# A change to a kernel

A Trainium2 kernel in raw Bass. Each change is traced through the code before it is run; then its result is given, and at the end why.

## The inputs

From the reference program:

~~~python
D_MODEL = 1024
BATCH = 1
SEQ = 512
DEPTH = 2
CTX_LEN = 256
GRID_W = 64
D_MIX = D_MODEL
ML_HEADS = 4
ML_DV = D_MIX // (2 * ML_HEADS)
ML_DK = ML_DV // 2
ML_CHUNK = 64
CONV_W = 5
NA_HEADS = 8
NA_DH = (D_MIX - ML_HEADS * ML_DV) // NA_HEADS
NA_WIN_H = 8
NA_WIN_W = 16
NA_QB = 16
NA_BAND_W = 2 * NA_WIN_W
ROPE_BASE = 10000.0
PEER_HEADS = 8
PEER_NKEYS = 128
PEER_EXPERTS = PEER_NKEYS * PEER_NKEYS
PEER_TOPK = 16
PEER_DKEY = 256
PEER_TB = 128
N_MOD = 6
ML_QK_W = 2 * ML_HEADS * ML_DK
ML_V_W = ML_HEADS * ML_DV
ML_G_W = 4 * ML_HEADS
NA_W = NA_HEADS * NA_DH
D_IN = ML_QK_W + 2 * ML_V_W + ML_G_W + 3 * NA_W
DEEPNORM_ALPHA = (2.0 * DEPTH) ** 0.25
DEEPNORM_BETA = (8.0 * DEPTH) ** -0.25
LN_EPS = 1e-5
kernel_name = 'hybrid_mlstm_natten_peer_dit'
_drawn_inputs = setup_inputs
def setup_inputs(seed: int = 0) -> dict:
    key = jax.random.key(seed)
    ks = jax.random.split(key, 20)
    f32 = jnp.float32
    def nrm(k, shape, scale):
        return scale * jax.random.normal(k, shape, f32)
    L = DEPTH
    gate_base = jnp.repeat(jnp.array([0.0, 3.0, 0.0, 3.0], f32), ML_HEADS)
    return {
        'x': nrm(ks[0], (BATCH, SEQ, D_MODEL), 1.0),
        'c': nrm(ks[1], (BATCH, D_MODEL), 1.0),
        'ctx': nrm(ks[2], (BATCH, CTX_LEN, D_MODEL), 1.0),
        'c_ctx': nrm(ks[3], (D_MODEL,), 1.0),
        'ada_w': nrm(ks[4], (L, D_MODEL, N_MOD * D_MODEL), D_MODEL ** -0.5),
        'ada_b': nrm(ks[5], (L, N_MOD * D_MODEL), 0.02),
        'w_in': nrm(ks[6], (L, D_MODEL, D_IN), D_MODEL ** -0.5),
        'b_gate': gate_base + nrm(ks[7], (L, ML_G_W), 0.1),
        'conv_w': nrm(ks[8], (L, CONV_W, ML_QK_W), CONV_W ** -0.5),
        'ml_norm_w': 1.0 + nrm(ks[9], (L, ML_V_W), 0.1),
        'na_rpb': nrm(ks[10], (L, NA_HEADS, 2 * NA_WIN_H - 1, 2 * NA_WIN_W - 1), 0.1),
        'w_out': nrm(ks[11], (L, D_MIX, D_MODEL), DEEPNORM_BETA * D_MIX ** -0.5),
        'ln1_w': 1.0 + nrm(ks[12], (L, D_MODEL), 0.1),
        'ln1_b': nrm(ks[13], (L, D_MODEL), 0.02),
        'peer_wq': nrm(ks[14], (L, D_MODEL, PEER_HEADS * PEER_DKEY), D_MODEL ** -0.5),
        'peer_keys': nrm(ks[15], (L, PEER_HEADS, 2, PEER_NKEYS, PEER_DKEY // 2), (PEER_DKEY // 2) ** -0.5),
        'peer_up': nrm(ks[16], (L, PEER_EXPERTS, D_MODEL), D_MODEL ** -0.5),
        'peer_down': nrm(ks[17], (L, PEER_EXPERTS, D_MODEL), DEEPNORM_BETA),
        'ln2_w': 1.0 + nrm(ks[18], (L, D_MODEL), 0.1),
        'ln2_b': nrm(ks[19], (L, D_MODEL), 0.02),
    }
def setup_inputs(seed=0):
    import zlib
    import numpy as np
    out = dict(_drawn_inputs(seed))
    spreads = {}
    factors = {'na_rpb': 4.967}
    for name, (base, spread) in spreads.items():
        noise = np.random.default_rng([zlib.crc32(name.encode()), seed]).standard_normal(out[name].shape)
        drawn = base * np.exp(spread * noise) if base else spread * noise
        out[name] = jnp.asarray(drawn.astype(out[name].dtype))
    for name, factor in factors.items():
        out[name] = (out[name] * factor).astype(out[name].dtype)
    return out
~~~

## The kernel

This version passes the check below. Parts that the changes do not touch are left out, as marked.

~~~python
from contextlib import ExitStack
import numpy as np
import concourse.bass as bass
from concourse import mybir
F32 = mybir.dt.float32
U32 = mybir.dt.uint32
BF16 = mybir.dt.bfloat16
ALU = mybir.AluOpType
ACT = mybir.ActivationFunctionType
AX = mybir.AxisListType
P = 128
D = 1024
KD = D // P
L = 2
CTX, SEQ = 256, 512
NT, NCT = (CTX + SEQ) // P, CTX // P
T = CTX + SEQ
GRID_W = 64
ROWS = SEQ // GRID_W
MLH, DV, DK = 4, 128, 64
NAH, DH = 8, 64
QB, BAND, WIN = 16, 32, 16
NBAND = GRID_W // QB
BAND_LO = [min(max(b * QB - WIN // 2, 0), GRID_W - BAND) for b in range(NBAND)]
LOC = ROWS * BAND
N_MOD = 6
SH1, SC1, G1, SH2, SC2, G2 = range(N_MOD)
D_IN = 3088
COL_ML, COL_V, COL_O, COL_G, COL_NQ, COL_NK, COL_NV = 0, 512, 1024, 1536, 1552, 2064, 2576
PH, NKEY, TOPK = 8, 128, 16
NEXP = NKEY * NKEY
ALPHA = (2.0 * L) ** 0.25
EPS = 1e-5
LOWEST = -3.0e38
MASKED = -1.0e30
RING = 8
EXP_AT, NORM_AT = 11, 14
LEAD = 2
C_ID, C_ROT, C_TRI, C_IOTA, C_KEEP, C_MASK, C_COS, C_SIN, C_END = 0, 128, 256, 512, 528, 528, 1552, 2064, 2576
def shape_constants():
# ... lines 41 to 51 left out
    for b in range(NBAND):
# ... lines 53 to 56 left out
        c[:, C_MASK + b * LOC:C_MASK + (b + 1) * LOC] = np.tile(np.where(ok, 0.0, MASKED), (1, ROWS))
# ... lines 58 to 64 left out
    def __init__(self, eng, sem, token=None):
        self.eng, self.sem, self.token, self.n = eng, sem, token, 0
    def link(self, ins):
        self.n += 1
        ins.then_inc(self.sem, 1)
        self.eng.wait_ge(self.sem, self.n)
        return ins
    def restart(self):
        self.eng.sem_inc(self.token, 1)
        self.eng.sem_clear(self.sem)
        self.n = 0
# ... lines 76 to 82 left out
    def ml(c):
        out = [("M", c, "x", "a")]
        if q_ctx or c >= 2:
            out.append(("M", c, "c", "a"))
        return out
# ... lines 88 to 102 left out
OFF_F = [sum(6 - m for m in range(i)) * P for i in range(6)]
OFF_B = [0, 5 * P, 11 * P, 12 * P, 14 * P, 17 * P]
N_BLK = 21 * P
def at_f(i, j):
    return OFF_F[i] + (j - i) * P
def at_b(i, j):
    if i < NCT:
        return OFF_B[i] + ((j - NCT) * P if j >= NCT else 4 * P + j * P)
    return OFF_B[i] + (j - NCT) * P
def b_sources(j):
    return list(range(j, NCT)) if j < NCT else [0, 1] + list(range(j, NT))
def tile_spans(l):
    return [(0, 1), (1, 2), (2, NT - 1), (NT - 1, NT)] if l < L - 1 else [(0, NT - NCT - 1), (NT - NCT - 1, NT - NCT)]
def attention_jobs(l):
    return [(b, h) for b in range(NBAND + (NCT if l < L - 1 else 0)) for h in range(NAH)]
SCORE_SLOTS = 3
OUT_BANK = (3, 6)
TURN_LAG, VALUES_LAG, KEEP_LAG = 2, 3, 4
def mlstm_tile_at(n, lag, tiles):
    k = (n - lag) // 2
    return k if (n - lag) % 2 == 0 and 0 <= k < tiles else None
def key_chunks(m, tiles):
    return range(m * 2 * PH // tiles, (m + 1) * 2 * PH // tiles)
BAND_DMAS = NBAND * (P // BAND)
def last_job(jobs, kind):
    return max(n for n, j in enumerate(jobs) if j[0] == kind) + 1
def chunk_end(jobs, c):
    kind, i = "MQK"[c // 4], c % 4
    return max(n for n, j in enumerate(jobs) if j[:2] == (kind, i)) + 1
def ordinals(jobs):
    count, out = {"v": 0, "a": 0}, []
    for j in jobs:
        count[j[3]] += 1
        out.append(count[j[3]])
    return out
def build(nc, xin, cT, consts, ada_w, ada_b, w_in, wg, bg, convw, ml_norm_w, bias, w_out, ln1, wqT, keysT,
          updown, ln2, mod_d, negm_d, out):
    with ExitStack() as ctx:
        def sb(name, shape, dt=F32):
            return ctx.enter_context(nc.sbuf_tensor(name, shape, dt))
        X = sb("X", [P, NT, D])
        CN = sb("CN", [P, C_KEEP])
        modcol = sb("modcol", [P, L, N_MOD * KD, 2])
        sT = sb("sT", [P, KD, 2])
        epsc = sb("epsc", [P, 1])
        ARENA_W = 45900
        arena = sb("arena", [P, ARENA_W])
        ident = CN[:, C_ID:C_ID + P]
        rot = CN[:, C_ROT:C_ROT + P]
        iota = CN[:, C_IOTA:C_IOTA + TOPK]
        class Region:
            def __init__(self, at=0):
                self.at = at
            def __call__(self, *shape):
                n = int(np.prod(shape))
                v = arena[:, self.at:self.at + n]
                self.at += n
                assert self.at <= ARENA_W, self.at
                if len(shape) == 2:
                    return v.rearrange("p (a b) -> p a b", a=shape[0])
                if len(shape) == 3:
                    return v.rearrange("p (a b c) -> p a b c", a=shape[0], b=shape[1])
                return v
# ... lines 166 to 208 left out
        H = r(NT, 512)
# ... lines 210 to 219 left out
        def diagonal(h, i):
            at, step = (wd_at, mixer_top)[h % 2] + at_f(i, i), N_BLK + at_b(i, i) - at_f(i, i)
            return arena[:, at:at + 2 * step].rearrange("p (d n) -> p d n", d=2)[:, :, 0:P]
# ... lines 223 to 237 left out
        u = r(D)
        u_next = r(D)
        uTs = r(KD, P)
        g2r = r(D)
        ln2r = r(2, D)
        junk = r(D)
        prod = junk.bitcast(BF16).rearrange("p (a d) -> p a d", a=2)
        diag = r(2, P)
        zero = r(P)
        idx16 = r(TOPK).bitcast(U32)
        sc = r(2, NKEY)
        cand2 = sc.rearrange("p a b -> p (a b)")
        tv = r(2, TOPK)
        ti = r(2, TOPK).bitcast(U32)
# ... lines 252 to 257 left out
        eidx_all = r((NT + 1) * PH * TOPK).bitcast(U32)
        gate_all = r((NT + 1) * PH * TOPK)
        gsum = r(PH)
        dots = r(TOPK)
        acts = r(TOPK)
        lns2 = r(2, 6)
        mv2 = r(2)
        sd2 = r(2)
        ring = r(RING, 2 * D)
        keys = Region(keys_at)(2 * PH, NKEY)
        assert keys_at + 2 * PH * NKEY <= mixer_top
        r = Region(mixT_end)
        ln1r = r(2, D)
        wq_slots = [r(D)]
        assert r.at <= heads_top
        r = Region(heads_top)
        wo = r(KD, D)
# ... lines 275 to 281 left out
        ps = [ctx.enter_context(nc.psum_tensor(f"ps{i}", [P, 512], F32)) for i in range(8)]
        sems = {}
        def sem(name):
            if name not in sems:
                sems[name] = ctx.enter_context(nc.semaphore(name))
            return sems[name]
        barrier = sem("stage_barrier")
        bar_n = {}
        def meet(e, who):
            bar_n[who] = bar_n.get(who, 0) + 1
            e.drain()
            e.sem_inc(barrier, 1)
            e.wait_ge(barrier, 5 * bar_n[who])
            e.sem_inc(sem("stage_passed"), 1)
        def reset(e, who, scope, ch=None):
            if who == "dve":
                for name, x in sems.items():
                    if name.startswith(scope):
                        ins = e.sem_clear(x)
                ch.link(ins)
            meet(e, who)
# ... lines 303 to 306 left out
        def _(e):
# ... lines 308 to 323 left out
            for l in range(L):
# ... lines 325 to 332 left out
                def load_tok(n):
                    col = (COL_V, COL_O, COL_NV)[n]
                    e.dma_start(wtok[:, n % 2], wv[:, :, col:col + 512]).then_inc(sem(f"L.wtok_loaded{n % 2}"), 16)
# ... lines 336 to 352 left out
                for b in range(NBAND):
                    for q in range(P // BAND):
                        at = (q % 2) * GRID_W + BAND_LO[b]
                        e.dma_start(vband[q * BAND:(q + 1) * BAND, 2 * b:2 * b + 2, :],
                                    vlat[at:at + BAND, q // 2:NT - NCT:2, :]).then_inc(sem("L.bands_placed"), 16)
                meet(e, "sp")
                e.dma_start(nwrow, ml_norm_w[l:l + 1, :].to_broadcast([P, 512])).then_inc(sem("L.nw_loaded"), 16)
# ... lines 360 to 374 left out
                def mod_row(dst, cnd, v, name):
                    e.dma_start(dst, mod_d[l, cnd:cnd + 1, v * D:(v + 1) * D].to_broadcast([P, D])).then_inc(sem(name), 16)
# ... lines 377 to 389 left out
                meet(e, "sp")
                mod_row(g2r, cnd, G2, "L.row2_loaded")
                e.dma_start(ln2r[:].rearrange("p a b -> p (a b)"), ln2[l:l + 1, :].to_broadcast([P, 2 * D])).then_inc(sem("L.row2_loaded"), 16)
                if l < L - 1:
                    e.wait_ge(sem("L.u_ready"), NCT)
                    mod_row(sc2r, 1, SC2, "L.u_rows_changed")
                    mod_row(sh2r, 1, SH2, "L.u_rows_changed")
                    e.wait_ge(sem("L.acc_free"), NCT + 1)
                    mod_row(g2r, 1, G2, "L.g_row_changed")
                if l < L - 1:
                    meet(e, "sp")
                    reset(e, "sp", "L.")
            for t in range(NT - NCT):
                e.wait_ge(sem("L.tile_done"), t + 1)
# ... lines 404 to 406 left out
        def _(e):
# ... lines 408 to 423 left out
            for l in range(L):
# ... lines 425 to 478 left out
                def head_scores(h, i):
                    m, o = h * NT + i, (h % 2) * DK
                    if m >= 2:
                        e.wait_ge(sem("L.w_ready"), m - 1)
                    kk = mlqk[o:o + DK, 2 + h // 2, i * P:(i + 1) * P]
                    mm = e.matmul(ps[m % 2][:], kk, mlqk[o:o + DK, h // 2, CTX:T], start=True, stop=True)
                    if i < NCT and q_ctx:
                        mm = e.matmul(ps[2 + m % 2][:, 0:CTX], kk, mlqk[o:o + DK, h // 2, 0:CTX], start=True, stop=True)
                    mm.then_inc(sem("L.s_ready"), 1)
                def head_sums(h, j):
                    m = h * (NT - t0) + j - t0
                    if j == t0:
                        e.wait_ge(sem("L.w_ready"), (h + 1) * NT)
                    if m >= 2:
                        e.wait_ge(sem("L.h_done"), m - 1)
                    bank = ps[4 + m % 2]
                    for d, src, at in ((0, list(range(j + 1)), at_f), (1, b_sources(j), at_b)):
                        for i in src:
                            mm = e.matmul(bank[:, d * (DV + 1):(d + 1) * (DV + 1)], WD2[h % 2][:, d, at(i, j):at(i, j) + P],
                                          vml[:, i, h, :], start=(i == src[0]), stop=(i == src[-1]))
                    mm.then_inc(sem("L.num_ready"), 1)
# ... lines 500 to 506 left out
                def scores(n):
                    b, h = att[n]
                    if n >= SCORE_SLOTS:
                        e.wait_ge(sem("L.p_exp"), n - SCORE_SLOTS + 1)
                    bank = ps[n % SCORE_SLOTS]
                    o, c = (h % 2) * DH, h // 2
                    q = nq[o:o + DH, c, CTX + b * P:CTX + (b + 1) * P] if b < NBAND else nq[o:o + DH, c, (b - NBAND) * P:(b - NBAND + 1) * P]
                    if b < NBAND:
                        kb = nk[o:o + DH, c, CTX:T].rearrange("p (r w) -> p r w", w=GRID_W)[:, :, BAND_LO[b]:BAND_LO[b] + BAND]
                        e.matmul(bank[:, 0:LOC], q, kb, start=True, stop=True)
                    e.matmul(bank[:, LOC:512], q, nk[o:o + DH, c, 0:CTX], start=True, stop=True).then_inc(sem("L.s_att"), 1)
                def turn(n):
                    e.wait_ge(sem("L.p_ready"), n + 1)
                    if n == 0:
                        e.wait_ge(sem("L.bands_placed"), 16 * BAND_DMAS)
                        e.wait_ge(sem("L.h_done"), MLH * (NT - t0))
                    if n >= 2:
                        e.wait_ge(sem("L.pT_ready"), n - 1)
                    for a in range(0 if att[n][0] < NBAND else 2, 4):
                        mm = e.transpose(ps[4 + n % 2][:, a * P:(a + 1) * P], prob[:, n % SCORE_SLOTS, a * P:(a + 1) * P], ident)
                    mm.then_inc(sem("L.pT_mm"), 1)
                def values(n):
                    b, h = att[n]
                    e.wait_ge(sem("L.pT_ready"), n + 1)
                    if n >= 2:
                        e.wait_ge(sem("L.o_att"), n - 1)
                    first = 0 if b < NBAND else 2
                    for a in range(first, 4):
                        vt = 2 * b + a if a < 2 else 2 * NBAND + a - 2
                        mm = e.matmul(ps[OUT_BANK[n % 2]][:, 0:P], vband[:, vt, (h // 2) * P:(h // 2 + 1) * P],
                                      probT[:, n % 2, a * P:(a + 1) * P], start=(a == first), stop=(a == 3))
                    mm.then_inc(sem("L.o_mm"), 1)
                def turn_mlstm(k):
                    e.wait_ge(sem("L.mlout"), k + 1)
                    if k >= 1:
                        e.wait_ge(sem("L.mlT_evac"), k)
                    for h in range(MLH):
                        mm = e.transpose(ps[7][:, h * P:(h + 1) * P], H[:, t0 + k, h * P:(h + 1) * P], ident)
                    mm.then_inc(sem("L.mlT"), 1)
# ... lines 546 to 557 left out
                for t in range(t0, NT):
# ... lines 559 to 566 left out
                    for c in key_chunks(m, NT - t0):
# ... lines 568 to 570 left out
                        for j in range(2):
# ... lines 572 to 574 left out
                            for k in range(4):
                                mm = e.matmul(ps[4 + n % 4][:, k * P:(k + 1) * P], wq_slots[c % len(wq_slots)][:, (4 * j + k) * P:(4 * j + k + 1) * P],
                                              keys[:, c, :], start=True, stop=True)
                            mm.then_inc(sem("L.wk_mm"), 1)
                meet(e, "pe")
                nt = NT - t0
                def turn_u(t):
                    e.wait_ge(sem("L.u_ready"), t + 1)
                    for k in range(KD):
                        mm = e.transpose(ps[4 + k // 4][:, (k % 4) * P:(k % 4 + 1) * P], u_next[:, k * P:(k + 1) * P], ident)
                    mm.then_inc(sem("L.uT_mm"), 1)
                def key_scores(unit, h, lead):
                    if lead < 2 or unit >= 1:
                        e.wait_ge(sem("L.route_read"), unit + 2 - lead)
                    bank = ps[2 + (unit % 2 if lead == 2 else 0)]
                    for k in range(KD):
                        mm = e.matmul(bank[:, 0:2 * NKEY], uTs[:, k, :], wk_flat[:, bass.ds(h * (2 * NKEY) + k * (2 * PH * NKEY), 2 * NKEY)],
                                      start=(k == 0), stop=(k == KD - 1))
                    mm.then_inc(sem("L.key_mm"), 1)
                def weigh(n, k):
                    e.wait_ge(sem("L.diag_ready"), n + (k + 1))
                    for hf in range(2):
                        mm = e.matmul(ps[hf][:], diag[:, k % 2, :], ring[:, k % RING, D + hf * 512:D + (hf + 1) * 512],
                                      start=False, stop=False, skip_group_check=True)
                    mm.then_inc(sem("L.slot_done"), 1)
                def tile(t, more):
                    e.wait_ge(sem("L.acc_free"), t + 1)
                    for hf in range(2):
                        e.matmul(ps[hf][:], zero, ln2r[:, 0, 0:512], start=True, stop=False, skip_group_check=True)
                    if more:
                        turn_u(t + 1)
                    with e.Fori(0, PH - LEAD) as h:
                        key_scores(t * PH + h + LEAD, h + LEAD, 1)
                        for k in range(TOPK):
                            weigh(t * (PH * TOPK) + h * TOPK, k)
                    if more:
                        e.wait_ge(sem("L.uT_ready"), t + 2)
                        e.sem_inc(sem("pe_token"), 1)
                    with e.Fori(0, LEAD) as h:
                        if more:
                            key_scores(t * PH + h + PH, h, 1)
                        for k in range(TOPK):
                            weigh(t * (PH * TOPK) + h * TOPK + (PH - LEAD) * TOPK, k)
                    for hf in range(2):
                        mm = e.matmul(ps[hf][:], zero, ln2r[:, 0, 0:512], start=False, stop=True, skip_group_check=True)
                    mm.then_inc(sem("L.acc_ready"), 1)
                turn_u(0)
                e.wait_ge(sem("L.uT_ready"), 1)
                for h in range(LEAD):
                    key_scores(h, h, 2)
                e.wait_ge(sem("L.row2_loaded"), 32)
# ... lines 626 to 636 left out
        def _(e):
# ... lines 638 to 641 left out
            for l in range(L):
# ... lines 643 to 646 left out
                def silu(c):
                    e.wait_ge(sem("L.conv_done"), c + 1)
                    if c >= 2:
                        e.wait_ge(sem("L.rope_done"), c - 1)
                    if q_ctx or c >= 2:
                        e.activation(mlqk[:, c, 0:CTX], cvs[:, c % 2, 0:CTX], ACT.Silu).then_inc(sem("L.silu_ctx"), 1)
                    e.activation(ysil[:, c % 2, :], cvs[:, c % 2, 260:772], ACT.Silu).then_inc(sem("L.silu_done"), 1)
# ... lines 654 to 730 left out
                for n in range(len(att) + TURN_LAG):
# ... lines 732 to 740 left out
                    if n >= TURN_LAG:
# ... lines 742 to 744 left out
                        if m >= 2:
                            e.wait_ge(sem("L.o_mm"), m - 1)
                        e.activation(probT[:, m % 2, a0:512], ps[4 + m % 2][:, a0:512], ACT.Copy).then_inc(sem("L.pT_ready"), 1)
                    k = mlstm_tile_at(n, 5, NT - t0)
                    if k is not None:
                        t = t0 + k
                        e.wait_ge(sem("L.mlT"), k + 1)
                        e.activation(mixT[:, 0:MLH, t * P:(t + 1) * P], ps[7][:, :].rearrange("p (h t) -> p h t", h=MLH), ACT.Copy).then_inc(sem("L.mlT_evac"), 1)
                meet(e, "act")
                for t in range(t0, NT):
                    e.wait_ge(sem("L.var1"), t - t0 + 1)
                    e.activation(sd[:, 0:1], mv[:, 1:2], ACT.Sqrt, bias=epsc[:, 0:1]).then_inc(sem("L.sd1"), 1)
                    for c in key_chunks(t - t0, NT - t0):
                        for j in range(2):
                            n = 2 * c + j
                            e.wait_ge(sem("L.wk_mm"), n + 1)
                            e.activation(wk[:, 4 * j:4 * j + 4, c * NKEY:(c + 1) * NKEY], ps[4 + n % 4][:, :].rearrange("p (k n) -> p k n", k=4), ACT.Copy).then_inc(sem("L.wk_evac"), 1)
                meet(e, "act")
                nt = NT - t0
                def keep_uT(t):
                    e.wait_ge(sem("L.uT_mm"), t + 1)
                    e.sem_inc(sem("act_token"), 1)
                    e.wait_ge(sem("L.key_mm"), t * PH)
                    e.sem_inc(sem("act_token"), 1)
                    for j in range(2):
                        ins = e.activation(uTs[:, 4 * j:4 * j + 4, :], ps[4 + j][:, :].rearrange("p (k n) -> p k n", k=4), ACT.Copy)
                    ins.then_inc(sem("L.uT_ready"), 1)
                def gate_exp(un):
                    e.wait_ge(sem("L.route_done"), un + 1)
                    e.sem_inc(sem("act_token"), 1)
                    e.activation(gate_all[:, bass.ds(un * TOPK, TOPK)], gate_all[:, bass.ds(un * TOPK, TOPK)], ACT.Exp).then_inc(sem("L.gexp"), 1)
                def unit(un, route):
                    for k in range(TOPK):
                        e.wait_ge(sem("L.dot_done"), un * TOPK + (k + 1))
                        e.activation(acts[:, k:k + 1], dots[:, k:k + 1], ACT.Gelu_apprx_tanh).then_inc(sem("L.act_done"), 1)
                        if k == EXP_AT and route:
                            gate_exp(un + LEAD)
                def tile(t, more):
                    with e.Fori(0, PH - LEAD) as h:
                        unit(t * PH + h, True)
                    if more:
                        keep_uT(t + 1)
                    with e.Fori(0, LEAD) as h:
                        unit(t * PH + h + (PH - LEAD), more)
                    e.wait_ge(sem("L.var2"), t + 1)
                    e.activation(sd2[:, 0:1], mv2[:, 1:2], ACT.Sqrt, bias=epsc[:, 0:1]).then_inc(sem("L.sd2"), 1)
                e.wait_ge(sem("L.uT_mm"), 1)
                for j in range(2):
                    ins = e.activation(uTs[:, 4 * j:4 * j + 4, :], ps[4 + j][:, :].rearrange("p (k n) -> p k n", k=4), ACT.Copy)
                ins.then_inc(sem("L.uT_ready"), 1)
                for h in range(LEAD):
                    gate_exp(h)
                for ta, tb in tile_spans(l):
                    if tb - ta > 1:
                        with e.Fori(ta, tb) as t:
# ... lines 800 to 806 left out
        def _(e):
            e.memset(epsc[:], EPS).then_inc(sem("eps_set"), 1)
            meet(e, "pool")
            for l in range(L):
# ... lines 811 to 813 left out
                for n in range(2 * NBAND):
                    e.wait_ge(sem(f"L.bias_loaded{n % 2}"), 16 * (n // 2 + 1))
                    for q in range(4):
                        ins = e.tensor_tensor(biasb[:, n % 2, q, :], biasb[:, n % 2, q, :], masks[:, n // 2, :], ALU.add)
                    ins.then_inc(sem("L.bias_ready"), 1)
                meet(e, "pool")
                meet(e, "pool")
                nt = NT - (0 if q_ctx else NCT)
                e.sem_inc(sem("L.slot_done"), RING)
                with e.Fori(0, nt * PH) as un:
                    for k in range(TOPK):
                        if k % RING == 0:
                            e.wait_ge(sem("L.idx_ready"), un * 2 + (k // RING + 1))
                            e.sem_inc(sem("pool_token"), 1)
                        e.wait_ge(sem("L.slot_done"), un * TOPK + (k + 1))
                        e.sem_inc(sem("pool_token"), 1)
                        e.indirect_dma_start(ring[:, k % RING, :], None, updown,
                                             bass.IndirectOffsetOnAxis(ap=idx16[:, k:k + 1], axis=0)).then_inc(sem(f"rows{k % RING}"), 16)
                if l < L - 1:
                    meet(e, "pool")
                    reset(e, "pool", "L.")
        @block.vector
        def _(e):
            ch = Chain(e, sem("dve_chain"))
            lc = Chain(e, sem("dve_loop_chain"), sem("dve_restarts"))
            e.wait_ge(sem("adab_loaded"), 16)
            for n in range(24):
                e.wait_ge(sem("mod_mm"), n + 1)
                one = 1.0 if (n % 12) // 2 in (SC1, SC2) else 0.0
                e.scalar_tensor_tensor(out=modrow[0:2, n * 512:(n + 1) * 512], in0=ps[n % 4][0:2, :], scalar=one,
                                       in1=adab[0:2, n * 512:(n + 1) * 512], op0=ALU.add, op1=ALU.add).then_inc(sem("mod_row"), 1)
            e.wait_ge(sem("modcol_t"), L)
            for l in range(L):
                e.tensor_copy(modcol[:, l].rearrange("p a b -> p (a b)"), ps[4 + l][:, 0:2 * N_MOD * KD])
            meet(e, "dve")
            for l in range(L):
# ... lines 850 to 933 left out
                def args(h, i):
                    nm, WD = negm[:, h % 2], WD2[h % 2]
                    if i >= t0:
                        e.tensor_scalar(WD[:, 0, at_f(i, i):at_f(i, i) + P], nm[:, 0, i * P:(i + 1) * P], gc[:, 0, i, h:h + 1], 0.0, ALU.add, ALU.min)
                        e.tensor_scalar(WD[:, 1, at_b(i, i):at_b(i, i) + P], nm[:, 1, i * P:(i + 1) * P], gc[:, 1, i, 4 + h:5 + h], 0.0,
                                        ALU.add, ALU.min).then_inc(sem("L.arg_ready"), 1)
                    else:
                        e.sem_inc(sem("L.arg_ready"), 1)
                def apply(h, i):
# ... lines 943 to 948 left out
                    SX, SC = ps[m % 2], ps[2 + m % 2]
# ... lines 950 to 987 left out
                def head_norm(t):
                    if t == t0:
                        e.wait_ge(sem("L.hsd"), 1)
                        e.wait_ge(sem("L.nw_loaded"), 16)
                        ch.link(e.reciprocal(rstd[:, t0 * MLH:], rstd[:, t0 * MLH:]))
                    for h in range(MLH):
                        n = t * MLH + h
                        ins = e.tensor_scalar(H[:, t, h * DV:(h + 1) * DV], H[:, t, h * DV:(h + 1) * DV], stat[:, n, 0:1], rstd[:, n:n + 1], ALU.subtract, ALU.mult)
                    ch.link(ins)
                    ch.link(e.tensor_tensor(H[:, t, :], H[:, t, :], nwrow, ALU.mult))
                    e.tensor_tensor(H[:, t, :], H[:, t, :], sigo[:, t, :], ALU.mult).then_inc(sem("L.mlout"), 1)
                att = attention_jobs(l)
                e.wait_ge(sem("L.bands_placed"), 16 * BAND_DMAS)
                for n in range(len(att) + KEEP_LAG):
                    s = n % SCORE_SLOTS
                    if n < len(att):
# ... lines 1004 to 1008 left out
                        if b < NBAND:
                            half = 2 * b + h // 4
                            e.wait_ge(sem("L.bias_ready"), half + 1)
                            e.tensor_tensor(ps[s][:, 0:LOC], ps[s][:, 0:LOC], biasb[:, half % 2, h % 4, :], ALU.add).then_inc(sem("L.bias_used"), 1)
                            e.wait_ge(sem("L.bias_used"), n + 1)
                        e.tensor_reduce(nmax[:, s:s + 1], ps[s][:, a0:512], AX.X, ALU.max, negate=True).then_inc(sem("L.nmax_ready"), 1)
                    if 1 <= n <= len(att):
                        m = n - 1
# ... lines 1017 to 1038 left out
                for t in range(t0, NT):
# ... lines 1040 to 1055 left out
                    ch.link(e.tensor_tensor(w, w, ln1r[:, 0, :], ALU.mult))
                    ch.link(e.tensor_tensor(X[:, t, :], w, ln1r[:, 1, :], ALU.add))
                meet(e, "dve")
                if True:
                    nt = NT - t0
                    u_before = 0 if l == 0 else PH * NT
                    UN = TOPK
                    def route(un, bank=2):
                        e.wait_ge(sem("L.key_mm"), un + 1)
                        e.sem_inc(sem("L.dve_token"), 1)
                        S = [ps[bank][:, hf * NKEY:(hf + 1) * NKEY] for hf in range(2)]
                        e.max(tv[:, 0, 0:8], S[0])
                        yield
                        lc.link(e.max(tv[:, 1, 0:8], S[1]))
                        yield
                        for hf in range(2):
                            e.max_index(ti[:, hf, 0:8], tv[:, hf, 0:8], S[hf])
                            yield
                        e.match_replace(sc[:, 0, :], tv[:, 0, 0:8], S[0], LOWEST)
                        yield
                        e.match_replace(sc[:, 1, :], tv[:, 1, 0:8], S[1], LOWEST).then_inc(sem("L.route_read"), 1)
                        e.wait_ge(sem("L.route_read"), un + 2)
                        e.sem_inc(sem("L.dve_token"), 1)
                        yield
                        e.max(tv[:, 0, 8:16], sc[:, 0, :])
                        yield
                        lc.link(e.max(tv[:, 1, 8:16], sc[:, 1, :]))
                        yield
                        for hf in range(2):
                            e.max_index(ti[:, hf, 8:16], tv[:, hf, 8:16], sc[:, hf, :])
                            yield
                        lc.link(e.tensor_tensor(cand.rearrange("p (a b) -> p a b", a=TOPK), tv[:, 0, :].unsqueeze(2).to_broadcast([P, TOPK, TOPK]),
                                                tv[:, 1, :].unsqueeze(1).to_broadcast([P, TOPK, TOPK]), ALU.add))
                        yield
                        lc.link(e.max(tt[:, 0:8], cand))
                        yield
                        e.max_index(pos[:, 0:8], tt[:, 0:8], cand)
                        yield
                        lc.link(e.match_replace(cand2, tt[:, 0:8], cand, LOWEST))
                        yield
                        lc.link(e.max(tt[:, 8:16], cand2))
                        yield
                        lc.link(e.max_index(pos[:, 8:16], tt[:, 8:16], cand2))
                        yield
                        e.tensor_scalar(hilo[:, 0, :], pos, 4, None, ALU.logical_shift_right)
                        lc.link(e.tensor_scalar(hilo[:, 1, :], pos, 15, None, ALU.bitwise_and))
                        yield
                        for hf in range(2):
                            o3 = oh.rearrange("p (k a) -> p k a", k=TOPK)
                            lc.link(e.tensor_tensor(o3, hilo[:, hf, :].unsqueeze(2).to_broadcast([P, TOPK, TOPK]),
                                                    iota.unsqueeze(1).to_broadcast([P, TOPK, TOPK]), ALU.is_equal))
                            yield
                            lc.link(e.tensor_tensor(o3, o3, ti[:, hf, :].unsqueeze(1).to_broadcast([P, TOPK, TOPK]), ALU.mult))
                            yield
                            lc.link(e.tensor_reduce(e1[:, hf, :], o3, AX.X, ALU.add))
                            yield
                        lc.link(e.tensor_scalar(e1[:, 0, :], e1[:, 0, :], float(NKEY), float(l * NEXP), ALU.mult, ALU.add))
                        yield
                        e.tensor_tensor(eidx_all[:, bass.ds(un * UN, UN)], e1[:, 0, :], e1[:, 1, :], ALU.add)
                        e.tensor_scalar(gate_all[:, bass.ds(un * UN, UN)], tt, tt[:, 0:1], None, ALU.subtract).then_inc(sem("L.route_done"), 1)
                        e.wait_ge(sem("L.route_done"), un + 1)
                        yield
                    def stage_index(un, half):
                        e.tensor_copy(idx16[:, 8 * half:8 * half + 8], eidx_all[:, bass.ds(un * UN + 8 * half, 8)]).then_inc(sem("L.idx_ready"), 1)
                    def gate_norm(un):
                        e.wait_ge(sem("L.gexp"), un + 1)
                        e.sem_inc(sem("dve_token"), 1)
                        g = gate_all[:, bass.ds(un * TOPK, TOPK)]
                        lc.link(e.tensor_reduce(gsum[:, 0:1], g, AX.X, ALU.add))
                        lc.link(e.reciprocal(gsum[:, 1:2], gsum[:, 0:1]))
                        lc.link(e.tensor_scalar(g, g, gsum[:, 1:2], None, ALU.mult))
                    def make_diag(un, k):
                        e.wait_ge(sem("L.act_done"), un * UN + (k + 1))
                        e.wait_ge(sem("L.slot_done"), un * UN + (k - 1 + RING))
                        e.tensor_scalar(diag[:, k % 2, :], ident, acts[:, k:k + 1], gate_all[:, bass.ds(un * UN + k, 1)], ALU.mult, ALU.mult).then_inc(sem("L.diag_ready"), 1)
                    def unit(un, route_next):
                        lc.restart()
                        steps = route(un + LEAD) if route_next else iter(())
                        for k in range(TOPK):
                            e.wait_ge(sem(f"rows{k % RING}"), un * 32 + (32 * u_before + 16 * (k // RING + 1)))
                            e.tensor_tensor_reduce(prod[:, k % 2, :], ring[:, k % RING, 0:D], u, 1.0, 0.0, ALU.mult, ALU.add, dots[:, k:k + 1]).then_inc(sem("L.dot_done"), 1)
                            if k >= 1:
                                make_diag(un, k - 1)
                            if k % RING == RING - 1:
                                stage_index(un + 1, k // RING)
                            for _ in range(3):
                                next(steps, None)
                            if k == EXP_AT:
                                assert next(steps, None) is None
                            if k == NORM_AT and route_next:
                                gate_norm(un + LEAD)
                        make_diag(un, TOPK - 1)
                    def modulate(t):
                        e.wait_ge(sem("L.uT_mm"), t)
                        e.sem_inc(sem("dve_token"), 1)
                        lc.link(e.tensor_tensor(u_next, X[:, bass.ds(t + t0, 1), :].rearrange("p a d -> p (a d)"), sc2r, ALU.mult))
                        e.tensor_tensor(u_next, u_next, sh2r, ALU.add).then_inc(sem("L.u_ready"), 1)
                    def tile(t, more, static_first, late):
                        xt = X[:, bass.ds(t + t0, 1), :]
                        lc.restart()
                        lc.link(e.tensor_copy(u, u_next))
                        if more:
                            if l < L - 1 and not static_first:
                                e.wait_ge(sem("L.u_rows_changed"), 32)
                            modulate(t + 1)
                        with e.Fori(0, PH - LEAD) as h:
                            unit(t * PH + h, True)
                        with e.Fori(0, LEAD) as h:
                            unit(t * PH + h + (PH - LEAD), more)
                        if l < L - 1 and late:
                            e.wait_ge(sem("L.g_row_changed"), 16)
                        e.wait_ge(sem("L.acc_ready"), t + 1)
                        lc.restart()
                        for hf in range(2):
                            c = slice(hf * 512, (hf + 1) * 512)
                            ins = e.tensor_tensor(junk[:, c], ps[hf][:], g2r[:, c], ALU.mult)
                        ins.then_inc(sem("L.acc_free"), 1)
                        e.wait_ge(sem("L.acc_free"), t + 2)
                        lc.link(e.scalar_tensor_tensor(out=junk, in0=xt.rearrange("p a d -> p (a d)"), scalar=ALPHA, in1=junk, op0=ALU.mult, op1=ALU.add))
                        e.bn_stats(lns2[:, 0, :], junk[:, 0:512])
                        lc.link(e.bn_stats(lns2[:, 1, :], junk[:, 512:D]))
                        e.bn_aggr(mv2, lns2.rearrange("p a b -> p (a b)")).then_inc(sem("L.var2"), 1)
                        e.wait_ge(sem("L.sd2"), t + 1)
                        lc.link(e.reciprocal(sd2[:, 1:2], sd2[:, 0:1]))
                        lc.link(e.tensor_scalar(junk, junk, mv2[:, 0:1], sd2[:, 1:2], ALU.subtract, ALU.mult))
                        lc.link(e.tensor_tensor(junk, junk, ln2r[:, 0, :], ALU.mult))
                        lc.link(e.tensor_tensor(xt.rearrange("p a d -> p (a d)"), junk, ln2r[:, 1, :], ALU.add))
                        e.sem_inc(sem("L.tile_done"), 1)
                    e.memset(zero, 0.0).then_inc(sem("L.zero_set"), 1)
                    e.memset(eidx_all[:, nt * PH * UN:nt * PH * UN + UN], 0).then_inc(sem("L.zero_set"), 1)
                    e.sem_inc(sem("L.route_read"), 1)
                    e.sem_inc(sem("L.acc_free"), 1)
                    e.wait_ge(sem("L.u_rows_loaded"), 32)
                    lc.restart()
                    lc.link(e.tensor_tensor(u_next, X[:, t0, :], sc2r, ALU.mult))
                    e.tensor_tensor(u_next, u_next, sh2r, ALU.add).then_inc(sem("L.u_ready"), 1)
                    e.wait_ge(sem("L.u_ready"), 1)
                    for h in range(LEAD):
                        lc.restart()
                        for _ in route(h, 2 + h % 2):
                            pass
                        if h == 0:
                            stage_index(0, 0)
                            stage_index(0, 1)
                    for h in range(LEAD):
                        gate_norm(h)
                    e.wait_ge(sem("L.row2_loaded"), 32)
# ... lines 1203 to 1211 left out
def kernel(**inputs):
# ... lines 1213 to 1218 left out
    def inp(name, a):
        a = _np.ascontiguousarray(a)
        arrays[f"in_{name}"] = a
        return nc.dram_tensor(f"in_{name}", a.shape, _mybir.dt.from_np(a.dtype), kind="ExternalInput").ap()
# ... lines 1223 to 1234 left out
    args = [
# ... lines 1236 to 1250 left out
        nc.dram_tensor("mod_rows", (L, 2, N_MOD * D), _mybir.dt.float32).ap(),
        nc.dram_tensor("negm_rows", (L, 2, MLH, T), _mybir.dt.float32).ap(),
        nc.dram_tensor("out_0", (1, SEQ, D), _mybir.dt.float32, kind="ExternalOutput").ap(),
# ... lines 1254 to 1258 left out
~~~

## The check

Each version is built for the chip and then run in the instruction-level simulator with its race detector on. The run must end, and the outputs must be finite and agree with the reference within bounds. A version can fail by a data race, a semaphore race, a deadlock, NaN or inf, wrong values, a read of memory that it has not written, or a refusal by the build. The simulator fills memory that was never written with NaN and refuses most reads of bytes that still belong to an earlier tile. The race detector takes semaphore waits and drains, with what follows from them, as order. Queue order serves between TensorE's matmuls and transposes, except in the row-tile case below; on another engine it does not order a compute instruction's write after an earlier compute instruction's read, whatever the distance. It also counts as data races, when nothing orders them, two engines on one PSUM bank and 32-partition quadrant, reads included; two matmuls from different row tiles of one tiling mode into one bank and quadrant; and two Pool instructions in which different Q7 cores both read or both write the same 16 partitions, the cores being counted from each operand's start partition. A wait on an engine's compute instruction covers its earlier compute instructions. Most reads of SBUF or PSUM bytes last written under another tensor's name are refused, padding included.

## Change 1, to the kernel above

~~~diff
--- before.py
+++ after.py
@@ -145,7 +145,7 @@
         modcol = sb("modcol", [P, L, N_MOD * KD, 2])
         sT = sb("sT", [P, KD, 2])
         epsc = sb("epsc", [P, 1])
-        ARENA_W = 45900
+        ARENA_W = 46000
         arena = sb("arena", [P, ARENA_W])
         ident = CN[:, C_ID:C_ID + P]
         rot = CN[:, C_ROT:C_ROT + P]
@@ -242,7 +242,9 @@
         ln2r = r(2, D)
         junk = r(D)
         prod = junk.bitcast(BF16).rearrange("p (a d) -> p a d", a=2)
-        diag = r(2, P)
+        HALF = P // 2
+        diag = r(4, HALF)
+        id64 = r(HALF)
         zero = r(P)
         idx16 = r(TOPK).bitcast(U32)
         sc = r(2, NKEY)
@@ -263,7 +265,9 @@
         lns2 = r(2, 6)
         mv2 = r(2)
         sd2 = r(2)
+        other = r(D)
         ring = r(RING, 2 * D)
+        assert RING % 2 == 0
         keys = Region(keys_at)(2 * PH, NKEY)
         assert keys_at + 2 * PH * NKEY <= mixer_top
         r = Region(mixT_end)
@@ -581,42 +585,46 @@
                 def turn_u(t):
                     e.wait_ge(sem("L.u_ready"), t + 1)
                     for k in range(KD):
-                        mm = e.transpose(ps[4 + k // 4][:, (k % 4) * P:(k % 4 + 1) * P], u_next[:, k * P:(k + 1) * P], ident)
+                        mm = e.transpose(ps[6 + k // 4][:, (k % 4) * P:(k % 4 + 1) * P], u_next[:, k * P:(k + 1) * P], ident)
                     mm.then_inc(sem("L.uT_mm"), 1)
                 def key_scores(unit, h, lead):
                     if lead < 2 or unit >= 1:
                         e.wait_ge(sem("L.route_read"), unit + 2 - lead)
-                    bank = ps[2 + (unit % 2 if lead == 2 else 0)]
+                    bank = ps[4 + (unit % 2 if lead == 2 else 0)]
                     for k in range(KD):
                         mm = e.matmul(bank[:, 0:2 * NKEY], uTs[:, k, :], wk_flat[:, bass.ds(h * (2 * NKEY) + k * (2 * PH * NKEY), 2 * NKEY)],
                                       start=(k == 0), stop=(k == KD - 1))
                     mm.then_inc(sem("L.key_mm"), 1)
-                def weigh(n, k):
-                    e.wait_ge(sem("L.diag_ready"), n + (k + 1))
+                def weigh_pair(n, k):
+                    e.wait_ge(sem("L.diag_ready"), n + (k + 2))
                     for hf in range(2):
-                        mm = e.matmul(ps[hf][:], diag[:, k % 2, :], ring[:, k % RING, D + hf * 512:D + (hf + 1) * 512],
-                                      start=False, stop=False, skip_group_check=True)
-                    mm.then_inc(sem("L.slot_done"), 1)
+                        for s in range(2):
+                            for g in range(2):
+                                rows, to = slice(g * HALF, (g + 1) * HALF), (g + s) % 2 * HALF
+                                mm = e.matmul(ps[2 * g + hf][to:to + HALF, :], diag[rows, (k + s) % 4, :],
+                                              ring[rows, (k + s) % RING, D + hf * 512:D + (hf + 1) * 512],
+                                              start=False, stop=False, skip_group_check=True)
+                    mm.then_inc(sem("L.pair_done"), 1)
                 def tile(t, more):
                     e.wait_ge(sem("L.acc_free"), t + 1)
-                    for hf in range(2):
-                        e.matmul(ps[hf][:], zero, ln2r[:, 0, 0:512], start=True, stop=False, skip_group_check=True)
+                    for b in range(4):
+                        e.matmul(ps[b][:], zero, ln2r[:, 0, 0:512], start=True, stop=False, skip_group_check=True)
                     if more:
                         turn_u(t + 1)
                     with e.Fori(0, PH - LEAD) as h:
                         key_scores(t * PH + h + LEAD, h + LEAD, 1)
-                        for k in range(TOPK):
-                            weigh(t * (PH * TOPK) + h * TOPK, k)
+                        for k in range(0, TOPK, 2):
+                            weigh_pair(t * (PH * TOPK) + h * TOPK, k)
                     if more:
                         e.wait_ge(sem("L.uT_ready"), t + 2)
                         e.sem_inc(sem("pe_token"), 1)
                     with e.Fori(0, LEAD) as h:
                         if more:
                             key_scores(t * PH + h + PH, h, 1)
-                        for k in range(TOPK):
-                            weigh(t * (PH * TOPK) + h * TOPK + (PH - LEAD) * TOPK, k)
-                    for hf in range(2):
-                        mm = e.matmul(ps[hf][:], zero, ln2r[:, 0, 0:512], start=False, stop=True, skip_group_check=True)
+                        for k in range(0, TOPK, 2):
+                            weigh_pair(t * (PH * TOPK) + h * TOPK + (PH - LEAD) * TOPK, k)
+                    for b in range(4):
+                        mm = e.matmul(ps[b][:], zero, ln2r[:, 0, 0:512], start=False, stop=True, skip_group_check=True)
                     mm.then_inc(sem("L.acc_ready"), 1)
                 turn_u(0)
                 e.wait_ge(sem("L.uT_ready"), 1)
@@ -767,7 +775,7 @@
                     e.wait_ge(sem("L.key_mm"), t * PH)
                     e.sem_inc(sem("act_token"), 1)
                     for j in range(2):
-                        ins = e.activation(uTs[:, 4 * j:4 * j + 4, :], ps[4 + j][:, :].rearrange("p (k n) -> p k n", k=4), ACT.Copy)
+                        ins = e.activation(uTs[:, 4 * j:4 * j + 4, :], ps[6 + j][:, :].rearrange("p (k n) -> p k n", k=4), ACT.Copy)
                     ins.then_inc(sem("L.uT_ready"), 1)
                 def gate_exp(un):
                     e.wait_ge(sem("L.route_done"), un + 1)
@@ -786,11 +794,20 @@
                         keep_uT(t + 1)
                     with e.Fori(0, LEAD) as h:
                         unit(t * PH + h + (PH - LEAD), more)
+                    e.wait_ge(sem("L.acc_ready"), t + 1)
+                    e.sem_inc(sem("act_token"), 1)
+                    e.wait_ge(sem("L.other_free"), t + 1)
+                    e.sem_inc(sem("act_token"), 1)
+                    for g in range(2):
+                        at, to = (1 - g) * HALF, g * HALF
+                        for hf in range(2):
+                            ins = e.activation(other[to:to + HALF, hf * 512:(hf + 1) * 512], ps[2 * g + hf][at:at + HALF, :], ACT.Copy)
+                    ins.then_inc(sem("L.other_ready"), 1)
                     e.wait_ge(sem("L.var2"), t + 1)
                     e.activation(sd2[:, 0:1], mv2[:, 1:2], ACT.Sqrt, bias=epsc[:, 0:1]).then_inc(sem("L.sd2"), 1)
                 e.wait_ge(sem("L.uT_mm"), 1)
                 for j in range(2):
-                    ins = e.activation(uTs[:, 4 * j:4 * j + 4, :], ps[4 + j][:, :].rearrange("p (k n) -> p k n", k=4), ACT.Copy)
+                    ins = e.activation(uTs[:, 4 * j:4 * j + 4, :], ps[6 + j][:, :].rearrange("p (k n) -> p k n", k=4), ACT.Copy)
                 ins.then_inc(sem("L.uT_ready"), 1)
                 for h in range(LEAD):
                     gate_exp(h)
@@ -819,14 +836,15 @@
                 meet(e, "pool")
                 meet(e, "pool")
                 nt = NT - (0 if q_ctx else NCT)
-                e.sem_inc(sem("L.slot_done"), RING)
+                e.sem_inc(sem("L.pair_done"), RING // 2)
                 with e.Fori(0, nt * PH) as un:
                     for k in range(TOPK):
                         if k % RING == 0:
                             e.wait_ge(sem("L.idx_ready"), un * 2 + (k // RING + 1))
                             e.sem_inc(sem("pool_token"), 1)
-                        e.wait_ge(sem("L.slot_done"), un * TOPK + (k + 1))
-                        e.sem_inc(sem("pool_token"), 1)
+                        if k % 2 == 0:
+                            e.wait_ge(sem("L.pair_done"), un * (TOPK // 2) + (k // 2 + 1))
+                            e.sem_inc(sem("pool_token"), 1)
                         e.indirect_dma_start(ring[:, k % RING, :], None, updown,
                                              bass.IndirectOffsetOnAxis(ap=idx16[:, k:k + 1], axis=0)).then_inc(sem(f"rows{k % RING}"), 16)
                 if l < L - 1:
@@ -1060,7 +1078,7 @@
                     nt = NT - t0
                     u_before = 0 if l == 0 else PH * NT
                     UN = TOPK
-                    def route(un, bank=2):
+                    def route(un, bank=4):
                         e.wait_ge(sem("L.key_mm"), un + 1)
                         e.sem_inc(sem("L.dve_token"), 1)
                         S = [ps[bank][:, hf * NKEY:(hf + 1) * NKEY] for hf in range(2)]
@@ -1126,8 +1144,9 @@
                         lc.link(e.tensor_scalar(g, g, gsum[:, 1:2], None, ALU.mult))
                     def make_diag(un, k):
                         e.wait_ge(sem("L.act_done"), un * UN + (k + 1))
-                        e.wait_ge(sem("L.slot_done"), un * UN + (k - 1 + RING))
-                        e.tensor_scalar(diag[:, k % 2, :], ident, acts[:, k:k + 1], gate_all[:, bass.ds(un * UN + k, 1)], ALU.mult, ALU.mult).then_inc(sem("L.diag_ready"), 1)
+                        if k % 2 == 0:
+                            e.wait_ge(sem("L.pair_done"), un * (UN // 2) + (k // 2 - 1 + RING // 2))
+                        e.tensor_scalar(diag[:, k % 4, :], id64, acts[:, k:k + 1], gate_all[:, bass.ds(un * UN + k, 1)], ALU.mult, ALU.mult).then_inc(sem("L.diag_ready"), 1)
                     def unit(un, route_next):
                         lc.restart()
                         steps = route(un + LEAD) if route_next else iter(())
@@ -1166,11 +1185,17 @@
                             e.wait_ge(sem("L.g_row_changed"), 16)
                         e.wait_ge(sem("L.acc_ready"), t + 1)
                         lc.restart()
-                        for hf in range(2):
-                            c = slice(hf * 512, (hf + 1) * 512)
-                            ins = e.tensor_tensor(junk[:, c], ps[hf][:], g2r[:, c], ALU.mult)
+                        e.wait_ge(sem("L.other_ready"), t + 1)
+                        e.sem_inc(sem("dve_token"), 1)
+                        for g in range(2):
+                            own = slice(g * HALF, (g + 1) * HALF)
+                            for hf in range(2):
+                                c = slice(hf * 512, (hf + 1) * 512)
+                                ins = e.tensor_tensor(junk[own, c], ps[2 * g + hf][own, :], other[own, c], ALU.add)
                         ins.then_inc(sem("L.acc_free"), 1)
                         e.wait_ge(sem("L.acc_free"), t + 2)
+                        e.sem_inc(sem("L.other_free"), 1)
+                        lc.link(e.tensor_tensor(junk, junk, g2r, ALU.mult))
                         lc.link(e.scalar_tensor_tensor(out=junk, in0=xt.rearrange("p a d -> p (a d)"), scalar=ALPHA, in1=junk, op0=ALU.mult, op1=ALU.add))
                         e.bn_stats(lns2[:, 0, :], junk[:, 0:512])
                         lc.link(e.bn_stats(lns2[:, 1, :], junk[:, 512:D]))
@@ -1185,14 +1210,16 @@
                     e.memset(eidx_all[:, nt * PH * UN:nt * PH * UN + UN], 0).then_inc(sem("L.zero_set"), 1)
                     e.sem_inc(sem("L.route_read"), 1)
                     e.sem_inc(sem("L.acc_free"), 1)
+                    e.sem_inc(sem("L.other_free"), 1)
                     e.wait_ge(sem("L.u_rows_loaded"), 32)
                     lc.restart()
+                    lc.link(e.tensor_tensor(id64, ident[:, 0:HALF], ident[:, HALF:P], ALU.add))
                     lc.link(e.tensor_tensor(u_next, X[:, t0, :], sc2r, ALU.mult))
                     e.tensor_tensor(u_next, u_next, sh2r, ALU.add).then_inc(sem("L.u_ready"), 1)
                     e.wait_ge(sem("L.u_ready"), 1)
                     for h in range(LEAD):
                         lc.restart()
-                        for _ in route(h, 2 + h % 2):
+                        for _ in route(h, 4 + h % 2):
                             pass
                         if h == 0:
                             stage_index(0, 0)
~~~

### Trace

1. Hunks in order.
- `ARENA_W` goes from 45900 to 46000.
- `diag` becomes `r(4, HALF)`; `id64`, `other` and an even-`RING` assert are new.
- PE: `turn_u` moves to banks 6/7 and `key_scores` to 4/5. `weigh_pair` writes banks 0–3 in pieces of 64 partitions and increments `L.pair_done`. The zeroing and closing matmuls cover four banks.
- ACT: `keep_uT` and the first evacuation read banks 6/7. A new tile epilogue copies halves of banks 0–3 into `other`, with `L.other_free` and `L.other_ready`.
- Pool: `L.pair_done` replaces `L.slot_done`, preset to `RING // 2`.
- DVE: `route` uses bank 4. `make_diag` waits once per pair and reads `id64`. The epilogue adds PSUM to `other`, then multiplies by `g2r` in a separate instruction. The preamble sets `id64` and increments `L.other_free`.

2. Space. X is 24576 bytes per partition, CN 2112, modcol 768, sT 64, epsc 4 (32 padded), arena 184000. The sum is 211552 against about 208 KiB (about 212,800), so the tensors fit. Inside the arena the growth is 64 + 1024 = 1088 words (`diag` stays at 256). The region's start and lines 252 to 257 are left out, so its total cannot be formed. `assert self.at <= ARENA_W` would decide it, and nothing printed shows it failing.

3. Do the pair matmuls compute the right sum? `id64` row p holds a one at column p % 64, so `diag[rows, slot, :]` is diagonal over the 64 tokens of group g.
- g=0: s=0 goes to bank hf, partitions 0–63; s=1 goes to bank hf, partitions 64–127.
- g=1: s=0 goes to bank 2+hf, partitions 64–127; s=1 goes to bank 2+hf, partitions 0–63.

Own halves therefore hold even slots and the opposite halves odd ones. ACT copies `ps[2 * g + hf][at:at + HALF, :]` with at = 64 for g=0 into `other[0:64]`, and with at = 0 for g=1 into `other[64:128]`. DVE adds the own half. The sum is complete.

4. Can two row tiles meet in one bank? Row tile g writes only banks 2g and 2g+1, so group 0 has {0,1} and group 1 has {2,3}. `to` is 0 or 64, a legal column position. The zeroing matmul with `start=True` spans 128 partitions and 512 columns, so it sets every written-bit that later `start=False` matmuls need. The PSUM page of the Trainium skill gives that set-and-accumulate rule.

5. Counts of `L.pair_done`. Pool presets 4. For pair p, Pool waits p+1, meaning p−3 pairs are done, the last being p−4, which is the previous user of slots 2p % 8.
- p=0 to 3: the preset suffices.
- p=4: one completion is needed.
- un=1, k=0: p=8 waits 9, so pair 4 is done.

`make_diag` at even k waits p+3, meaning pairs up to p−2, the previous user of diag slots k % 4. At p=0 it waits 3, which the preset alone can meet. PE cannot increment before `L.diag_ready` reaches 2, so there is no ambiguity there. Odd k runs behind its partner's wait. PE waits n+k+2, covering both diags. The counts agree.

6. New banks 4–7. `key_scores` with lead 2 uses banks 4 and 5; `route(h, 4 + h % 2)` reads the same ones. Later units use bank 4 behind `wait_ge(sem("L.route_read"), unit + 1)`. `turn_u(t+1)` overwrites 6/7 after PE passed `L.uT_ready` t+1. The earlier users of 4–7 (`wk_mm`, `wk_evac`) end before the `meet`. No overlap remains.

7. Who writes `id64` and `other`? `id64` is written through `lc.link`, which waits for its completion before any `make_diag` on the same engine. `other` is written over all 128 partitions and 1024 columns before `L.other_ready`. Rewriting waits for `L.other_free` t+1: one from the preamble, then one per tile after `wait_ge(sem("L.acc_free"), t + 2)`, which covers the adds. Both close.

8. Can the epilogue hang? PE posts `L.acc_ready` after the last pair. ACT copies, DVE adds, DVE posts `L.acc_free`, and ACT then waits for `L.var2`. ACT's last gelu precedes its `L.acc_ready` wait, and DVE's last `make_diag` precedes its own. There is no cycle. ACT's reads of banks 0–3 precede DVE's by `L.other_ready`, so no bank is shared at one time.

9. What else hung on `L.acc_free`? In the old code it was incremented by `ins = e.tensor_tensor(junk[:, c], ps[hf][:], g2r[:, c], ALU.mult)`. Its completion therefore meant both "banks free" and "g2r read". The new increment sits on the add with `other`, and the g2r read follows it: `lc.link(e.tensor_tensor(junk, junk, g2r, ALU.mult))`.

The waiters are PE (`t + 1`, banks only), DVE itself, and the SP queue:
`e.wait_ge(sem("L.acc_free"), NCT + 1)`
`mod_row(g2r, 1, G2, "L.g_row_changed")`.

With NCT = 2, SP waits for 3 in layer 0 (`l < L - 1`). The values are 1 from the preamble, 2 after tile 0, and 3 after tile 1's add. On 3, SP may start the DMA that rewrites all of `g2r` with condition 1's row. On the same 3, DVE passes its own wait, does `sem_inc` on `L.other_free`, and only then issues tile 1's multiply, which reads `g2r`.

10. Does anything order that read before that write? `L.row2_loaded` lies earlier. `L.g_row_changed` is waited for in the `late` epilogue before `L.acc_ready`, so it orders the DMA before later tiles' reads, not after tile 1's. SP has no other wait between `L.acc_free` and the DMA; its earlier one, `L.u_ready` at NCT, is met sooner still. `lc` is a DVE-private chain and SP does not see it. The multiply and the DMA write touch the same 1024 words on all 128 partitions, unordered. In time, the DMA's fixed latency may let the multiply finish first, so the values could still come out right, but a race detector that takes only waits and drains as order sees a read and a write with no path between them.

11. Remaining places. `ln2r` is not rewritten within a layer. `sc2r` and `sh2r` wait on `L.u_ready`, whose increment is unchanged. `L.pair_done`, `L.other_free` and `L.other_ready` carry the `L.` prefix, and the vector block is emitted last, so the reset clears them.

12. Weighing. The pairing, counts, banks and halves hold. The one fault is the moved `g2r` read: it now follows the semaphore that licenses SP to overwrite `g2r`. It exists on every schedule, in layer 0 at context tile 1. The unseen arena total is a smaller risk of a refusal by the build. The forecast is a data race on `g2r` between the SP queue's DMA write and the DVE multiply.

Verdict before the run: it fails with a data race (chance of passing: 5 in 100).

### Result

The version failed with a data race.

~~~text
RaceCondition: Single-core race (core 0)
READ(arena) without proper synchronization with prior op WRITE(arena) that updates L.g_row_changed to 16, but this READ only waited on L.g_row_changed >= 0. The prior op is SDMA packets on HWDGE queue of SP (qSPDynamicHW) engines 0,1,2,3,4,5,6,7,8,9,10,11,12,13,14,15 (#113 on engine 0).
Prior Instruction I-245 :  SP DMACopy wait:S[L.acc_free]>=3 out=[dt.float32@arena_set+21504:[[46000, 128], [1, 1024]]] in=[dt.float32@mod_rows_set+11264:[[0, 128], [1, 1024]]] queue=qSPDynamicHW mode=Copy oob_is_err=True cce_op=AluOpType.bypass single_packet=False ant_dge_precooked=True  update:S[L.g_row_changed]+=16
Current Instruction I-11468 : DVE TensorTensor out=[dt.float32@arena_set+24576:[[46000, 128], [1, 1024]]] in=[dt.float32@arena_set+24576:[[46000, 128], [1, 1024]], dt.float32@arena_set+21504:[[46000, 128], [1, 1024]]] op=AluOpType.mult  update:S[dve_loop_chain]++1
~~~

## Trying a fix

Steps 9 and 10 found this race. `I-245` is SP's `mod_row(g2r, 1, G2, "L.g_row_changed")` after `L.acc_free` reaches 3; `I-11468` is the linked DVE multiply reading the same 1024 words at 21504. SP must wait for that multiply's completion instead.

~~~diff
--- before.py
+++ after.py
@@ -399,5 +399,5 @@
                     mod_row(sc2r, 1, SC2, "L.u_rows_changed")
                     mod_row(sh2r, 1, SH2, "L.u_rows_changed")
-                    e.wait_ge(sem("L.acc_free"), NCT + 1)
+                    e.wait_ge(sem("L.other_free"), NCT + 1)
                     mod_row(g2r, 1, G2, "L.g_row_changed")
                 if l < L - 1:
@@ -1195,6 +1195,6 @@
                         ins.then_inc(sem("L.acc_free"), 1)
                         e.wait_ge(sem("L.acc_free"), t + 2)
+                        lc.link(e.tensor_tensor(junk, junk, g2r, ALU.mult))
                         e.sem_inc(sem("L.other_free"), 1)
-                        lc.link(e.tensor_tensor(junk, junk, g2r, ALU.mult))
                         lc.link(e.scalar_tensor_tensor(out=junk, in0=xt.rearrange("p a d -> p (a d)"), scalar=ALPHA, in1=junk, op0=ALU.mult, op1=ALU.add))
                         e.bn_stats(lns2[:, 0, :], junk[:, 0:512])
~~~

`L.other_free` becomes 3 only after tile 1's multiply has completed, so SP's write follows the last read of the old row. PE can still reuse the banks on `L.acc_free`. ACT's count stays `t + 1`, with one increment from the preamble and one per tile, and DVE never needs ACT between the adds and the increment. No space is added. A race hidden by this one, in the row tiling or the new banks, is the remaining risk. Chance of passing: 88 in 100.

The patched version passed the check.

The run confirms that SP's wait on `L.other_free` at `NCT + 1`, posted after the linked multiply, closes the race, and the check finds no second fault behind it. The patched version was not run on a chip. The patch cures the fault and keeps the whole change, with PE still released by the adds. `other` is now released after a multiply that does not touch it, but ACT is held no longer by this: before it can come to its next wait on `L.other_free` it waits for `L.var2`, which DVE posts after that multiply.

## Why change 1 failed

A semaphore that a compute instruction increments covers that instruction and the compute instructions before it on that engine, not one issued later. Between SP's DMA and a DVE read, the check takes only semaphore waits and drains, with what follows from them, as order. In the passing kernel the incrementing instruction itself read `g2r`, so a count of 3 meant that the read was done.

A chip can be harmed: the Trainium skill's DMA page gives a first byte after about 0.6 µs, while its VectorE page's fp32 `tensor_tensor` add formula `(N+151)/0.96`, applied to a 1024-element multiply, gives about 1.2 µs. The later part of tile 1's multiply may then read the other condition's row (not run).

The trace in hindsight. The forecast was right. Step 9 decided it: it listed the waiters of `L.acc_free` and found that the increment had moved off the instruction that reads `g2r`. Step 10 found no other path from that read to SP's write.

Step 12's "one fault" is borne out as far as the check goes: the patched version mends only this order, and it passed. The recounts hold: 211552 bytes, 1088 added words, Pool's wait of p+1 and `make_diag`'s of p+3.

Step 2 left the arena total open because of left-out lines; the version was built and ran, which settles it. Step 10 took the value of `late` from lines that are not printed, but the fault does not rest on it.

To carry over. When an epilogue is split into several instructions, list every waiter of the semaphore it increments and check that each access the waiter relies on (the last read or write of a buffer that it overwrites, the last write of a buffer that it reads, the last access to a PSUM bank and quadrant that it touches) is made by a compute instruction no later than the compute instruction that now carries the increment, or is ordered before the waiter's own access by another wait or a drain.
